# A change to a kernel

A Trainium2 kernel in Tile for eight cores. Each change is traced through the code before it is run; then its result is given, and at the end why.

## The inputs

From the reference program:

~~~python
D_MODEL = 2048
BATCH = 1
SEQ = 512
DEPTH = 1
CHUNK = 64
N_META = 16
D_RWKV = 1024
RWKV_HEAD = 64
N_RWKV_HEADS = D_RWKV // RWKV_HEAD
D_DECAY_LORA = 64
D_AAA_LORA = 64
D_CONV = 1024
CONV_GROUP = 64
CONV_WIDTH = 3
RMS_EPS = 1e-6
LNX_EPS = 64e-5
RW_COLS = 4 * D_RWKV + D_DECAY_LORA + D_AAA_LORA
CV_COLS = 4 * D_CONV
IN_COLS = RW_COLS + CV_COLS
D_MIX = D_RWKV + D_CONV
kernel_name = "hymba_rwkv7_shortconv_block"
_drawn_inputs = setup_float32
def setup_float32(seed: int = 0) -> dict:
    key = jax.random.key(0)
    ks = jax.random.split(key, 20)
    f32 = jnp.float32
    x = jax.random.normal(ks[0], (BATCH, SEQ, D_MODEL), f32)
    meta_tokens = jax.random.normal(ks[1], (N_META, D_MODEL), f32)
    norm_in_g = 1.0 + 0.05 * jax.random.normal(ks[2], (DEPTH, D_MODEL), f32)
    w_in = jax.random.normal(ks[3], (DEPTH, D_MODEL, IN_COLS), f32) * D_MODEL ** -0.5
    mu_shift = jax.random.uniform(ks[4], (DEPTH, RW_COLS), f32)
    w0 = jax.random.uniform(ks[5], (DEPTH, D_RWKV), f32, minval=-6.0, maxval=1.0)
    w_lora_up = jax.random.normal(ks[6], (DEPTH, D_DECAY_LORA, D_RWKV), f32) * D_DECAY_LORA ** -0.5
    a0 = 0.1 * jax.random.normal(ks[7], (DEPTH, D_RWKV), f32)
    a_lora_up = jax.random.normal(ks[8], (DEPTH, D_AAA_LORA, D_RWKV), f32) * D_AAA_LORA ** -0.5
    k_k = 0.85 + 0.05 * jax.random.normal(ks[9], (DEPTH, D_RWKV), f32)
    k_a = 1.0 + 0.05 * jax.random.normal(ks[10], (DEPTH, D_RWKV), f32)
    r_k = 0.1 * jax.random.normal(ks[11], (DEPTH, N_RWKV_HEADS, RWKV_HEAD), f32)
    lnx_g = 1.0 + 0.05 * jax.random.normal(ks[12], (DEPTH, D_RWKV), f32)
    lnx_b = 0.01 * jax.random.normal(ks[13], (DEPTH, D_RWKV), f32)
    conv_w = jax.random.normal(ks[14], (DEPTH, CONV_WIDTH, D_CONV), f32) * CONV_WIDTH ** -0.5
    w_out = jax.random.normal(ks[15], (DEPTH, D_MIX, D_MODEL), f32) * D_MIX ** -0.5
    norm_f_g = 1.0 + 0.05 * jax.random.normal(ks[16], (D_MODEL,), f32)
    return {"x": x, "meta_tokens": meta_tokens, "norm_in_g": norm_in_g, "w_in": w_in,
            "mu_shift": mu_shift, "w0": w0, "w_lora_up": w_lora_up, "a0": a0,
            "a_lora_up": a_lora_up, "k_k": k_k, "k_a": k_a, "r_k": r_k,
            "lnx_g": lnx_g, "lnx_b": lnx_b, "conv_w": conv_w, "w_out": w_out,
            "norm_f_g": norm_f_g}
def setup_float32(seed=0):
    import zlib
    import numpy as np
    out = dict(_drawn_inputs(seed))
    spreads = {}
    factors = {'w_lora_up': 3.754,
     'a0': 5.063,
     'k_k': 12.272,
     'k_a': 3.761,
     'lnx_g': 3.981,
     'lnx_b': 28.445}
    for name, (base, spread) in spreads.items():
        noise = np.random.default_rng([zlib.crc32(name.encode()), seed]).standard_normal(out[name].shape)
        drawn = base * np.exp(spread * noise) if base else spread * noise
        out[name] = __import__('jax').numpy.asarray(drawn.astype(out[name].dtype))
    for name, factor in factors.items():
        out[name] = (out[name] * factor).astype(out[name].dtype)
    return out
def setup_inputs():
    return {k: jnp.asarray(v).astype(jnp.bfloat16) for k, v in setup_float32(0).items()}
~~~

## The kernel

This version passes the check below. Lines that stand in the diff are not repeated here, as marked.

~~~python
import numpy as np
import ml_dtypes
from concourse import mybir
import concourse.bass as bass
from concourse.libnrt import PhysicalAddress, get_dma_mask_from_physical
SH = ("core_a", "core_b", "hbm")
GROUPS = [list(range(8))]
BF = mybir.dt.bfloat16
F32 = mybir.dt.float32
AF = mybir.ActivationFunctionType
ALU = mybir.AluOpType
L, NM, D = 528, 16, 2048
HL = 264
def input_shard_spec():
    return {
        "w0": (None, SH), "a0": (None, SH), "k_k": (None, SH), "k_a": (None, SH),
        "r_k": (None, SH, None), "lnx_g": (None, SH), "lnx_b": (None, SH),
        "conv_w": (None, None, SH), "w_lora_up": (None, None, SH), "a_lora_up": (None, None, SH),
        "w_out": (None, None, SH), "norm_f_g": (SH,),
    }
def _consts():
    c = {}
    i64 = np.zeros((128, 64)); cen = np.zeros((128, 64)); mn = np.zeros((128, 128)); mb = np.zeros((128, 64)); mi = np.zeros((128, 64))
    t = np.arange(64)
    for h in range(2):
        for s in range(64):
            p = 64 * h + s
            i64[p, s] = 1
            cen[p, :] = -1.0 / 64
            cen[p, s] += 1
            mn[p, :64] = -1.0 * (t < s); mn[p, 64:] = -1.0 * (s < t)
            mb[p] = s < t
            mi[p] = s <= t
    c["i64"] = i64; c["cen"] = cen; c["mn"] = mn; c["mb"] = mb; c["mi"] = mi
    bo = np.zeros((128, 128)); bo[:64, :64] = 1; bo[64:, 64:] = 1
    c["bones"] = bo; c["bmean"] = bo / 64
    off, cur = {}, 0
    for k, v in c.items():
        off[k] = (cur, v.shape[1]); cur += v.shape[1]
    return np.concatenate(list(c.values()), 1), off
def _select():
    s = np.zeros((8, 82, 66 + 32))
    for r in range(8):
        for t in range(66):
            s[r, t if (r or t >= 16) else 66 + t, t] = 1
        s[r, :32, 66:] = np.eye(32)
    return s.reshape(8 * 82, 98)
def _peer(arm, r):
    node_base = arm.logical - arm.logical % 8
    for q in range(8):
        pa = PhysicalAddress.from_phys(arm.pa.host_device_id * 8 + q, node_id=arm.node_id_4)
        if pa.to_logical() == node_base + r:
            return pa
def kernel(tc, ins, outs):
    nc = tc.nc
    V, S, P, T = nc.vector, nc.scalar, nc.gpsimd, nc.tensor
    pid = nc.partition_id()
    out = outs[0]
    x, meta, w_in = ins["x"][0], ins["meta_tokens"], ins["w_in"][0]
    cst, off = _consts()
    cdram = nc.inline_tensor(cst.astype(ml_dtypes.bfloat16), name="cst_tab")
    sdram = nc.inline_tensor(_select().astype(ml_dtypes.bfloat16), name="sel_tab")
    from contextlib import ExitStack
    with ExitStack() as es:
        sb = es.enter_context(tc.sbuf_pool(name="sb", bufs=1))
# ... lines 66 to 71 stand in the diff
            return pp.tile(shape, dt, name=name, tag="pp")
        def pbank(name, shape, tag, dt=F32):
            return pr.tile(shape, dt, name=name, tag=tag)
        def after(late, *early):
            for e in early:
                tc.add_manual_dep(late.ins, e.ins.name, mybir.DependencyInfo(mybir.DependencyClass.NoSync, mybir.DependencyReason.DATA), reason="order")
        LNEXP, EXPTANH = "natural_log_exp_and_others", "exp_and_others"
        S.preload_act_table_set(LNEXP)
        warm = tl("warm", [128, 256])
        V.memset(warm[:], 1.0)
        pwm = pslot("pwm", [128, 2, 512])
        for i in range(16):
            T.matmul(pwm[:, i % 2, 0:256], lhsT=warm[:, 0:128], rhs=warm[:], start=True, stop=True)
        xm = tl("xm", [82, D])
        sel = tl("sel", [82, 98])
        prg = tl("prg", [16, 128])
        prow = tl("prow", [16, 128])
        ct = tl("ct", [128, cst.shape[1]])
        C = {k: ct[:, o:o + n] for k, (o, n) in off.items()}
        dma = nc.sync.dma_start
        wv = w_in.rearrange("(k p) c -> p k c", p=128)
        colbase = {"r": 0, "k": 1024, "v": 2048, "g": 3072, "Bg": 4224, "Cg": 5248, "hc": 6272, "gc": 7296}
        wt = {}
        mine = tl("mine", [128, 16, 66]); zsb = tl("zsb", [128, 66])
        def loadw(j, gate=None):
            wt[j] = wk.tile([128, 16, 128], BF, name=f"w_{j}", tag="w", bufs=5)
# ... lines 98 to 130 stand in the diff
            dma(out=gf[:], in_=ins["norm_f_g"][:].unsqueeze(0).to_broadcast([128, 256]))
        wo = tl("wo", [128, 16, 256])
        xres = tl("xres", [128, 4, 256])
        gf = tl("gf", [128, 256])
        agh = [tl(f"agh{j}", [128, 8, 4, 66]) for j in range(4)]
        agz = tl("agz", [128, 8, 66])
        mix, ag = {}, {}
        MK = [("c", 0), ("c", 1), ("r", 0), ("r", 1)]
        for b, hf in MK:
            mix[b, hf] = tl(f"mix{b}{hf}", [128, 256])
            ag[b, hf] = tl(f"ag{b}{hf}", [128, 8, 256])
        gb = tl("gb", [128, 4, 8, 258], mybir.dt.uint16)
        gbB, gbF = gb[:].bitcast(BF), gb[:].bitcast(F32)
        cc = es.enter_context(tc.collective(replica_groups=GROUPS, sems=13,
                                            shared_outs=[t[:] for t in agh] + [agz[:]] + [ag[k][:] for k in MK] + [gb[:]]))
        sem = dict(zip(["h0", "h1", "h2", "h3", "z"] + MK + [0, 1, 2, 3], cc.sems))
        def gather(key, dst, src):
            inc = cc.remote_dma_broadcast_einops(dst, src, remote_sem=sem[key], repeat="R p f -> S p R f")
            cc.wait_inc(sem[key], inc, acquire=[dst])
        epsb = tl("epsb", [128, 3], F32)
        V.memset(epsb[:, 0:1], 1e-6)
        V.memset(epsb[:, 1:2], 64e-5)
        V.memset(epsb[:, 2:3], 12.0 * float(np.log(2.0)))
        eps_in, eps_ln, b_kk = epsb[:, 0:1], epsb[:, 1:2], epsb[:, 2:3]
        smask = tl("smask", [128, L])
        P.memset(smask[:], 1.0)
        P.memset(smask[:, 0:1], 0.0)
        P.memset(smask[:, 16:L:64], 0.0)
        ss = tl("ss", [82, 2], F32)
        junk = tl("junk", [128, 2, 1024])
        S.activation(junk[0:82, 0], xm[:, 0:1024], AF.Square, accum_out=ss[:, 0:1])
        V.scalar_tensor_tensor(junk[0:82, 1], in0=xm[:, 1024:2048], scalar=1.0, in1=xm[:, 1024:2048], op0=ALU.mult, op1=ALU.mult, accum_out=ss[:, 1:2])
        sbias = tl("sbias", [82, 1], F32)
        V.tensor_scalar(sbias[:], ss[:, 1:2], 1.0 / D, 1e-6, op0=ALU.mult, op1=ALU.add)
        rs = tl("rs", [82, 1], F32)
        S.activation(rs[:], ss[:, 0:1], AF.Ln, scale=1.0 / D, bias=sbias[:])
        S.activation(rs[:], rs[:], AF.Exp, scale=-0.5)
        dh = tl("dh", [82, 66]); dl = tl("dl", [82, 66])
        V.tensor_scalar(dh[:], sel[:, 0:66], rs[:], None, op0=ALU.mult)
        V.scalar_tensor_tensor(dl[:], in0=sel[:, 0:66], scalar=rs[:], in1=dh[:], op0=ALU.mult, op1=ALU.subtract)
        psg = pbank("psg", [128, 16], "b2", BF)
        T.transpose(psg[:], prg[:], sel[0:16, 66:82])
        gin = tl("gin", [128, 16], F32)
        V.tensor_copy(gin[:], psg[:])
        for j in range(4):
            pt = pr.tile([128, 4, 66], F32, name="xp", tag=["a1", "b1", "a2", "b2"][j])
            for kk in range(4):
                k = 4 * j + kk
                T.matmul(pt[:, kk], lhsT=xm[:, 128 * k:128 * k + 128], rhs=dh[:], start=True, stop=False)
                T.matmul(pt[:, kk], lhsT=xm[:, 128 * k:128 * k + 128], rhs=dl[:], start=False, stop=True)
            if j != 1:
                V.tensor_tensor(mine[:, 4 * j:4 * j + 4], in0=pt[:], in1=gin[:, 4 * j:4 * j + 4].unsqueeze(2).to_broadcast([128, 4, 66]), op=ALU.mult)
            else:
                for kk in range(4):
# ... lines 185 to 190 stand in the diff
        V.tensor_copy(prm[:], pst[:])
        col = lambda j: prm[:, j:j + 1]
        mu1 = tl("mu1", [128, 5], F32)
        V.tensor_scalar(mu1[:], prm[:, 0:5], -1.0, 1.0, op0=ALU.mult, op1=ALU.add)
        hw = tl("hw", [128, 4], F32)
        V.tensor_scalar(hw[:], prm[:, 5:9], 0.5, None, op0=ALU.mult)
        ka1 = tl("ka1", [128, 1], F32)
# ... lines 198 to 221 stand in the diff
            n2 = pbank("n2", [128, HL], ("a1", "b1")[a])
            T.matmul(n2[:], lhsT=C["bones"], rhs=sq[:, sl], start=True, stop=True)
            V.tensor_scalar(n2s[:, sl], n2[:], 1e-24, None, op0=ALU.max)
# ... lines 225 to 243 stand in the diff
            for a in range(2):
                sl = slice(a * HL, (a + 1) * HL)
# ... lines 246 to 251 stand in the diff
        cum = tl("cum", [128, L], F32)
        V.tensor_tensor_scan(cum[:], smask[:], lw[:], 0.0, op0=ALU.mult, op1=ALU.add)
        Pb = tl("Pb", [128, L + 2])
        V.memset(Pb[:, 0:1], 1.0)
        S.activation(Pb[:, 1:L + 1], cum[:], AF.Exp)
        Pn = tl("Pn", [128, L])
        S.activation(Pn[:], cum[:], AF.Exp, scale=-1.0)
        PC = tl("PC", [128, 9], F32)
        S.activation(PC[:], cum[:, 15:L:64], AF.Exp)
        kPe = tl("kPe", [128, L])
        V.tensor_scalar(kPe[:], Pb[:, 0:L], col(7), None, op0=ALU.mult)
        V.tensor_copy(kPe[:, 16:L:64], col(7).to_broadcast([128, 8]))
        aa = tl("aa", [128, L]); fk = tl("fk", [128, L]); kaP = tl("kaP", [128, L]); fkP = tl("fkP", [128, L])
        V.tensor_scalar(aa[:], tha[:], 0.5, 0.5, op0=ALU.mult, op1=ALU.add)
        V.scalar_tensor_tensor(kaP[:], in0=aa[:], scalar=col(7), in1=Pn[:], op0=ALU.mult, op1=ALU.mult)
        V.tensor_scalar(fk[:], tha[:], hw[:, 3:4], ka1[:], op0=ALU.mult, op1=ALU.add)
        V.tensor_tensor(fkP[:], in0=fk[:], in1=Pn[:], op=ALU.mult)
        al = tl("al", [128, L]); be = tl("be", [128, L]); ka = tl("ka", [128, L])
        V.tensor_tensor(al[:], in0=kr[:], in1=kPe[:], op=ALU.mult)
        V.tensor_tensor(be[:], in0=kr[:], in1=kaP[:], op=ALU.mult)
        V.tensor_tensor(ka[:], in0=kt[:], in1=fkP[:], op=ALU.mult)
        hs = lambda h, n: slice(64 * h, 64 * h + n)
        class Grp:
            def __init__(g, gi, t0, n, c, tags):
                g.gi, g.t0, g.n, g.c, g.tags = gi, t0, n, c, tags
                g.ci = {0: 0, 1: 1, 2: 5}[gi]
                g.steps = 3 if gi == 2 else n
                g.rows = [hs(0, c), hs(1, c)] if c < 64 else [slice(0, 128)]
            def t(g, q):
                return slice(g.t0 + q * g.c, g.t0 + (q + 1) * g.c)
            def ps(g, nm, shape, w):
                return pr.tile(shape, F32, name=nm, tag=g.tags[w])
            def sbt(g, nm, shape, bufs=1):
                return wk.tile(shape, BF, name=f"{nm}_{g.gi}", bufs=bufs)
            def each(g, fn):
                for q in range(g.n):
                    for h in range(2):
                        fn(q, hs(h, g.c), hs(h, 64))
            def inverse(g):
                n, c = g.n, g.c
                pN = g.ps("pN", [128, 2, n, c], 0)
                def f(q, o, ch):
                    T.matmul(pN[o, 0, q], lhsT=al[ch, g.t(q)], rhs=be[ch, g.t(q)], start=True, stop=True)
                    T.matmul(pN[o, 1, q], lhsT=be[ch, g.t(q)], rhs=al[ch, g.t(q)], start=True, stop=True)
                g.each(f)
                PQ = g.sbt("PQ", [128, 2, n, c], 2)
                mn = C["mn"].rearrange("p (a b) -> p a b", a=2)
# ... lines 299 to 305 stand in the diff
                    T.matmul(pb_[o, q], lhsT=ka[ch, g.t(q)], rhs=al[ch, g.t(q)], start=True, stop=True)
                    T.matmul(pk[o, q], lhsT=ka[ch, g.t(q)], rhs=C["i64"][ch, :], start=True, stop=True)
                g.each(f)
                g.B3 = g.sbt("B3", [128, n, c])
                R = g.sbt("R", [128, n, c], 2)
                g.tr = g.sbt("tr", [128, 4, n, 64])
                for rw in g.rows:
                    m = rw.stop - rw.start
                    V.tensor_tensor(R[rw], in0=PQ[rw, 1], in1=C["i64"][rw, 0:c].unsqueeze(1).to_broadcast([m, n, c]), op=ALU.add)
# ... lines 315 to 328 stand in the diff
                        T.matmul(pn[o, 0, q], lhsT=PQ[o, 1, q], rhs=PQ[o, 0, q], start=True, stop=True)
# ... lines 330 to 355 stand in the diff
                    S.activation(LV[rw], lv[rw], AF.Copy)
                yield
                pw = g.ps("pw", [128, 2, n, 64], 0)
                def f(q, o, ch):
                    T.matmul(pw[o, 0, q], lhsT=g.R[o, q], rhs=g.tr[o, 0, q], start=True, stop=True)
                    T.matmul(pw[o, 1, q], lhsT=g.R[o, q], rhs=LV[o, q], start=True, stop=True)
                g.each(f)
                g.WU = g.sbt("WU", [128, 2, n, 64])
                for rw in g.rows:
                    V.tensor_scalar(g.WU[rw, 0], pw[rw, 0], -1.0, None, op0=ALU.mult)
                    S.activation(g.WU[rw, 1], pw[rw, 1], AF.Copy, scale=-1.0)
                yield
                if g.gi:
                    pg = g.ps("pg", [128, n, 64], 1)
                    g.each(lambda q, o, ch: T.matmul(pg[ch, q], lhsT=g.WU[o, 0, q], rhs=g.tr[o, 1, q], start=True, stop=True))
                    g.GT = g.sbt("GT", [128, n, 64])
                    V.tensor_tensor(g.GT[:], in0=pg[:], in1=C["i64"].unsqueeze(1).to_broadcast([128, n, 64]), op=ALU.add)
                g.pS = g.ps("pS", [128, n, 64], 0)
                def f(q, o, ch):
                    if q == g.steps:
                        return
                    T.matmul(g.pS[ch, q], lhsT=g.tr[o, 2, q], rhs=g.tr[o, 3, q], start=True, stop=False)
                    T.matmul(g.pS[ch, q], lhsT=g.tr[o, 1, q], rhs=g.WU[o, 1, q], start=False, stop=True)
                g.each(f)
# ... lines 380 to 400 stand in the diff
                def f(q, o, ch):
                    T.matmul(pX[o, 0, q], lhsT=ka[ch, g.t(q)], rhs=rho[ch, g.t(q)], start=True, stop=True)
                    T.matmul(pX[o, 1, q], lhsT=be[ch, g.t(q)], rhs=rho[ch, g.t(q)], start=True, stop=True)
                g.each(f)
                X = g.sbt("X", [128, 2, n, c])
                V.tensor_tensor(X[:], in0=pX[:], in1=C["mi"].unsqueeze(1).unsqueeze(1).to_broadcast([128, 2, n, c]), op=ALU.mult)
                yield
                pq = g.ps("pq", [128, n, c], 1)
                def f(q, o, ch):
                    T.matmul(pq[ch, q], lhsT=g.WU[o, 0, q], rhs=X[o, 1, q], start=True, stop=True)
                g.each(f)
                Q = g.sbt("Q", [128, n, c])
# ... lines 413 to 475 stand in the diff
            S.activation(rsb[:], rst[:], AF.Exp, scale=-0.5)
            yn = wk.tile([128, 256], BF, name="yn")
            V.tensor_tensor(yn[:], in0=ysb[:, sl], in1=rsb[:], op=ALU.mult)
# ... lines 479 to 490 stand in the diff
                for r in range(8):
                    for i2 in range(2):
                        T.matmul(po[2 * hf + i2][:], lhsT=ag[b, hf][:, r, 128 * i2:128 * i2 + 128], rhs=wo[:, r + (8 if b == "c" else 0), :],
                                 start=(b, r) == ("r", 0), stop=(b, r) == ("c", 7))
        for i in range(4):
            hh = wk.tile([128, 256], F32, name="hh")
            V.tensor_tensor(hh[:], in0=po[i][:], in1=xres[:, i, :], op=ALU.add)
            S.activation(junk[:, 0, 0:256], hh[:], AF.Square, accum_out=gbF[:, i, 0, 128:129])
            V.tensor_tensor(gbB[:, i, 0, 0:256], in0=hh[:], in1=gf[:], op=ALU.mult)
            for arm in tc.SwitchCoreId([mybir.EngineType.Pool], n=128):
                me = arm.logical % 8
                dst = _peer(arm, 0)
                if me:
                    cc.remote_dma(gb[:, i, me, :], gb[:, i, 0, :], remote_sem=sem[i], pid=dst.pnc, routing_id=dst.rid,
                                  dma_engine_mask=get_dma_mask_from_physical(arm.pa.phys, dst.phys))
                else:
                    tot = sum(bin(get_dma_mask_from_physical(_peer(arm, r).phys, dst.phys)).count("1") for r in range(1, 8))
                    cc.wait_entry_barrier(synchronizes=[gb[:]])
                    cc.wait_inc(sem[i], tot, acquire=[gb[:, i]])
        for i in range(4):
            s8 = wk.tile([128, 1], F32, name="s8")
            V.reduce_sum(s8[:], gbF[:, i, :, 128], axis=mybir.AxisListType.X)
            S.activation(s8[:], s8[:], AF.Ln, scale=1.0 / D, bias=eps_in)
            S.activation(s8[:], s8[:], AF.Exp, scale=-0.5)
            ot = wk.tile([128, 8, 256], BF, name="ot")
            V.tensor_scalar(ot[:], gbB[:, i, :, 0:256], s8[:], None, op0=ALU.mult)
            nc.sync.dma_start(out=out[0, 128 * i:128 * i + 128, :], in_=ot[:].rearrange("p a b -> p (a b)"))
~~~

## The check

Each version is built for the chip and then run in the instruction-level simulator with its race detector on. The run must end, and the outputs must be finite and agree with the reference within bounds. A version can fail by a data race, a semaphore race, a deadlock, NaN or inf, wrong values, a read of memory that it has not written, or a refusal by the build. The simulator fills memory that was never written with NaN and refuses most reads of bytes that still belong to an earlier tile. Tile gives a tile its slot at its first write; tiles of one tag take their slots in the order in which the code first writes them, while other ready work may be reordered; a deadlock over slots is found when the kernel is built.

## Change 1, to the kernel above

~~~diff
--- before.py
+++ after.py
@@ -66,6 +66,7 @@
         wk = es.enter_context(tc.sbuf_pool(name="wk", bufs=2))
         pp = es.enter_context(tc.psum_pool(name="pp", bufs=2))
         pr = es.enter_context(tc.psum_pool(name="pr", bufs=1))
+        es.enter_context(tc.manual_schedule(engines={mybir.EngineType.PE}))
         def tl(name, shape, dt=BF):
             return sb.tile(shape, dt, name=name)
         def pslot(name, shape, dt=F32):
@@ -98,33 +99,36 @@
             if gate is not None:
                 V.tensor_copy(wt[j][0:1, 0, 0:1], gate)
             dma(out=wt[j][:], in_=wv[:, :, 4096:4224] if j == "lo" else wv[:, :, bass.ds(pid * 128 + colbase[j], 128)])
-        dma(out=xm[66:82, :], in_=meta[:, :])
-        dma(out=prg[:], in_=ins["norm_in_g"][0].rearrange("(k c) -> k c", c=128))
+        sdma, gdma = S.dma_start, P.dma_start
+        V.memset(prow[:], 0.0)
         dma(out=xm[16:66, :], in_=x[bass.ds(pid * 66, 50), :])
+        sdma(out=xm[66:82, :], in_=meta[:, :])
+        sdma(out=prg[:], in_=ins["norm_in_g"][0].rearrange("(k c) -> k c", c=128))
         before = nc.s_assert_within(pid * 66 - ((pid + 7) >> 3) * 16, 0, 446, skip_runtime_bounds_check_because="66 r - 16 for r in 1..7, 0 for r = 0")
         dma(out=xm[0:16, :], in_=x[bass.ds(before, 16), :])
+        sdma(out=prow[4:5, :], in_=ins["mu_shift"][:, 4096:4224])
         dma(out=sel[:], in_=sdram[bass.ds(pid * 82, 82), :])
+        sdma(out=prow[5:6, :], in_=ins["w0"][:, :])
+        dma(out=prow[0:4, :], in_=ins["mu_shift"][0, 0:4096].rearrange("(j c) -> j c", j=4)[:, bass.ds(pid * 128, 128)])
         loadw("k")
-        dma(out=ct[:], in_=cdram[:, :])
+        gdma(out=prow[9:10, :], in_=ins["r_k"][:].rearrange("a h n -> a (h n)"))
+        gdma(out=prow[10:11, :], in_=ins["lnx_g"][:, :])
+        gdma(out=prow[11:12, :], in_=ins["lnx_b"][:, :])
+        gdma(out=prow[12:15, :], in_=ins["conv_w"][0])
+        for j, nm in enumerate(["a0", "k_k", "k_a"]):
+            dma(out=prow[6 + j:7 + j, :], in_=ins[nm][:, :])
         lup = tl("lup", [128, 128])
         dma(out=lup[0:64, :], in_=ins["w_lora_up"][0])
         dma(out=lup[64:128, :], in_=ins["a_lora_up"][0])
-        V.memset(prow[:], 0.0)
-        dma(out=prow[4:5, :], in_=ins["mu_shift"][:, 4096:4224])
-        for j, nm in enumerate(["w0", "a0", "k_k", "k_a"]):
-            dma(out=prow[5 + j:6 + j, :], in_=ins[nm][:, :])
-        dma(out=prow[0:4, :], in_=ins["mu_shift"][0, 0:4096].rearrange("(j c) -> j c", j=4)[:, bass.ds(pid * 128, 128)])
-        dma(out=prow[9:10, :], in_=ins["r_k"][:].rearrange("a h n -> a (h n)"))
-        dma(out=prow[10:11, :], in_=ins["lnx_g"][:, :])
-        dma(out=prow[11:12, :], in_=ins["lnx_b"][:, :])
-        dma(out=prow[12:15, :], in_=ins["conv_w"][0])
+        dma(out=ct[:], in_=cdram[:, :])
         def late_loads():
             loadw("v", mine[0:1, 15, 0:1])
             loadw("lo")
             loadw("r")
+            loadw("g")
         def later_loads():
-            loadw("g", zsb[0:1, 0:1])
-            for j in ["gc", "hc", "Cg", "Bg"]:
+            loadw("gc", zsb[0:1, 0:1])
+            for j in ["hc", "Cg", "Bg"]:
                 loadw(j)
             dma(out=wo[:], in_=ins["w_out"][0].rearrange("(k p) c -> p k c", p=128))
             dma(out=xres[:], in_=x.rearrange("(i p) c -> p i c", p=128)[:, :, bass.ds(pid * 256, 256)])
@@ -185,6 +189,68 @@
                     S.activation(mine[:, 4 * j + kk], pt[:, kk], AF.Copy, scale=gin[:, 4 * j + kk:4 * j + kk + 1])
             gather(f"h{j}", agh[j][:].rearrange("p r k t -> p r (k t)"), mine[:, 4 * j:4 * j + 4].rearrange("p k t -> p (k t)"))
         late_loads()
+        h2 = lambda ap: ap.rearrange("p (a b) -> p a b", a=2)
+        class Fill:
+            todo, ps, k = [], None, 0
+        def fill(n):
+            for _ in range(n):
+                if not Fill.todo:
+                    return
+                j, done = Fill.todo[0]
+                if Fill.ps is None:
+                    Fill.ps, Fill.k = pslot("psp", [128, 2, 512]), 0
+                k = Fill.k
+                for a in range(2):
+                    T.matmul(Fill.ps[:, a, 0:HL].rearrange("p (r t) -> p r t", r=4), lhsT=wt[j][:, k, :], rhs=agh[k // 4][:, 4 * a:4 * a + 4, k % 4, :],
+                             start=k == 0, stop=k == 15)
+                Fill.k += 1
+                if Fill.k == 16:
+                    ps, Fill.ps = Fill.ps[:, :, 0:HL], None
+                    Fill.todo.pop(0)
+                    done(ps)
+        def shift(j, src, mi):
+            t1 = wk.tile([128, L + 2], BF, name="t1")
+            V.memset(t1[:, 0:1], 0.0)
+            S.activation(h2(t1[:, 1:L + 1]), src, AF.Copy, scale=col(mi))
+            o = p_[j]
+            V.scalar_tensor_tensor(h2(o[:]), in0=src, scalar=mu1[:, mi:mi + 1], in1=h2(t1[:, 0:L]), op0=ALU.mult, op1=ALU.add)
+            return o
+        p_ = {j: tl(f"p_{j}", [128, L]) for j in ("lo", "k", "v", "r", "g")}
+        kt, v_, r_, g_, lo = p_["k"], p_["v"], p_["r"], p_["g"], p_["lo"]
+        sq = tl("sq", [128, L]); rho = tl("rho", [128, L]); kp = tl("kp", [128, L]); rk1 = tl("rk1", [128, 512])
+        tg = tl("tg", [128, 512]); sg = tl("sg", [128, 512])
+        tgc = tl("tgc", [128, L]); sgc = tl("sgc", [128, L]); hc = tl("hc", [128, L]); u = tl("u", [128, L])
+        c1 = tl("c1", [128, 512]); c2 = tl("c2", [128, L])
+        marks = {}
+        def done_k(ps):
+            shift("k", ps, 1)
+            S.activation(sq[:], kt[:], AF.Square, scale=col(7))
+        def done_r(ps):
+            shift("r", ps, 0)
+        def done_g(ps):
+            shift("g", ps, 3)
+            marks["g"] = S.activation(tg[:], g_[:, 16:L], AF.Tanh, scale=0.5)
+            V.tensor_scalar(tg[:], tg[:], 0.5, 0.5, op0=ALU.mult, op1=ALU.add)
+            V.tensor_tensor(sg[:], in0=tg[:], in1=g_[:, 16:L], op=ALU.mult)
+        def done_gc(ps):
+            marks["gc"] = S.activation(h2(tgc[:]), ps, AF.Tanh, scale=0.5)
+            V.scalar_tensor_tensor(h2(sgc[:]), in0=h2(tgc[:]), scalar=1.0, in1=ps, op0=ALU.add, op1=ALU.mult)
+        def done_hc(ps):
+            S.activation(h2(hc[:]), ps, AF.Copy)
+        def done_Cg(ps):
+            V.tensor_tensor(h2(u[:]), in0=h2(hc[:]), in1=ps, op=ALU.mult)
+            V.tensor_scalar(c1[:], u[:, 16:L], cwh[:, 2:3], None, op0=ALU.mult)
+            V.scalar_tensor_tensor(c1[:], in0=u[:, 15:L - 1], scalar=cwh[:, 1:2], in1=c1[:], op0=ALU.mult, op1=ALU.add)
+            V.scalar_tensor_tensor(c1[:], in0=u[:, 14:L - 2], scalar=cwh[:, 0:1], in1=c1[:], op0=ALU.mult, op1=ALU.add)
+            V.tensor_tensor(c2[:, 16:L], in0=c1[:], in1=sgc[:, 16:L], op=ALU.mult)
+        def done_Bg(pbg):
+            V.tensor_tensor(mix["c", 0][:, 0:248], in0=c2[:, 16:264], in1=pbg[:, 0, 16:264], op=ALU.mult)
+            V.tensor_tensor(mix["c", 0][:, 248:256], in0=c2[:, 264:272], in1=pbg[:, 1, 0:8], op=ALU.mult)
+            gather(("c", 0), ag["c", 0][:], mix["c", 0][:])
+            V.tensor_tensor(mix["c", 1][:], in0=c2[:, 272:528], in1=pbg[:, 1, 8:264], op=ALU.mult)
+            gather(("c", 1), ag["c", 1][:], mix["c", 1][:])
+        Fill.todo = [("k", done_k), ("v", lambda ps: shift("v", ps, 2)), ("r", done_r), ("g", done_g), ("gc", done_gc), ("hc", done_hc), ("Cg", done_Cg), ("Bg", done_Bg)]
+        fill(12)
         prm = tl("prm", [128, 16], F32)
         pst = pbank("pst", [128, 16], "a1", BF)
         T.transpose(pst[:], prow[:], sel[0:16, 66:82])
@@ -198,24 +264,7 @@
         V.tensor_scalar(ka1[:], prm[:, 8:9], -0.5, 1.0, op0=ALU.mult, op1=ALU.add)
         cwh = tl("cwh", [128, 3], F32)
         V.tensor_scalar(cwh[:], prm[:, 12:15], 0.5, None, op0=ALU.mult)
-        h2 = lambda ap: ap.rearrange("p (a b) -> p a b", a=2)
-        def proj(j):
-            ps = pslot("psp", [128, 2, 512])
-            for k in range(16):
-                for a in range(2):
-                    T.matmul(ps[:, a, 0:HL].rearrange("p (r t) -> p r t", r=4), lhsT=wt[j][:, k, :], rhs=agh[k // 4][:, 4 * a:4 * a + 4, k % 4, :],
-                             start=k == 0, stop=k == 15)
-            return ps[:, :, 0:HL]
-        def shift(j, src, mi):
-            t1 = wk.tile([128, L + 2], BF, name="t1")
-            V.memset(t1[:, 0:1], 0.0)
-            S.activation(h2(t1[:, 1:L + 1]), src, AF.Copy, scale=col(mi))
-            o = tl(f"p_{j}", [128, L])
-            V.scalar_tensor_tensor(h2(o[:]), in0=src, scalar=mu1[:, mi:mi + 1], in1=h2(t1[:, 0:L]), op0=ALU.mult, op1=ALU.add)
-            return o
-        kt = shift("k", proj("k"), 1)
-        sq = tl("sq", [128, L])
-        S.activation(sq[:], kt[:], AF.Square, scale=col(7))
+        fill(4 + 7)
         n2s = tl("n2s", [128, L], F32)
         for a in range(2):
             sl = slice(a * HL, (a + 1) * HL)
@@ -225,19 +274,22 @@
         S.activation(n2s[:], n2s[:], AF.Ln, scale=float(2.0 ** 24))
         ri = tl("ri", [128, L])
         ri_i = S.activation(ri[:], n2s[:], AF.Exp, scale=-0.5, bias=b_kk)
-        after(S.preload_act_table_set(EXPTANH), ri_i)
+        pre2 = S.preload_act_table_set(EXPTANH)
+        after(pre2, ri_i)
         kr = tl("kr", [128, L])
         V.tensor_tensor(kr[:], in0=kt[:], in1=ri[:], op=ALU.mult)
-        pz = pbank("pz", [128, 66], "a1")
+        fill(4)
+        pz = pbank("pz", [128, 66], "a2")
         for k in range(16):
             T.matmul(pz[:], lhsT=wt["lo"][:, k, :], rhs=mine[:, k], start=k == 0, stop=k == 15)
         S.activation(zsb[:], pz[:], AF.Copy)
+        gather("z", agz[:], zsb[:])
         later_loads()
-        gather("z", agz[:], zsb[:])
+        fill(5 + 16)
         agzf = agz[:].rearrange("p r t -> p (r t)")
-        lo = shift("lo", h2(agzf), 4)
+        shift("lo", h2(agzf), 4)
         tw = tl("tw", [64, L])
-        S.activation(tw[:], lo[0:64, :], AF.Tanh)
+        after(S.activation(tw[:], lo[0:64, :], AF.Tanh), pre2)
         th = tl("th", [128, L], F32)
         tha = tl("tha", [128, L])
         for rows, src, dst, bi, tags in ((slice(0, 64), tw[:], th, 0, ("a2", "b2")), (slice(64, 128), lo[64:128, :], tha, 1, ("a1", "b1"))):
@@ -246,6 +298,7 @@
                 ps = pbank("pup", [128, HL], tags[a])
                 T.matmul(ps[:], lhsT=lup[rows, :], rhs=src[:, sl], start=True, stop=True)
                 S.activation(dst[:, sl], ps[:], AF.Tanh, scale=0.5, bias=hw[:, bi:bi + 1])
+        fill(18)
         c5 = float(0.5 * np.exp(-0.5))
         lw = tl("lw", [128, L], F32)
         V.tensor_scalar(lw[:], th[:], -c5, -c5, op0=ALU.mult, op1=ALU.add)
@@ -299,7 +352,6 @@
                 for rw in g.rows:
                     m = rw.stop - rw.start
                     V.tensor_tensor(PQ[rw], in0=pN[rw], in1=mn[rw, :, 0:c].unsqueeze(2).to_broadcast([m, 2, n, c]), op=ALU.mult)
-                yield
                 pB = g.ps("pB", [128, 512], 1)
                 pb_ = pB[:, 0:n * c].rearrange("p (a b) -> p a b", a=n); pk = pB[:, 256:256 + n * 64].rearrange("p (a b) -> p a b", a=n)
                 def f(q, o, ch):
@@ -315,14 +367,7 @@
                     V.tensor_tensor(g.B3[rw], in0=pb_[rw], in1=C["mb"][rw, 0:c].unsqueeze(1).to_broadcast([m, n, c]), op=ALU.mult)
                     S.activation(g.tr[rw, 2], pk[rw], AF.Copy)
                 yield
-                p4 = g.ps("p4", [128, 2, n, 64], 1)
-                for w, src in enumerate([al, be]):
-                    g.each(lambda q, o, ch: T.matmul(p4[o, w, q], lhsT=src[ch, g.t(q)], rhs=C["i64"][ch, :], start=True, stop=True))
-                for rw in g.rows:
-                    S.activation(g.tr[rw, 0:2], p4[rw], AF.Copy)
-                yield
-                m_ = 2
-                while m_ < c:
+                def square(PQ, m_):
                     kk = 2 if 2 * m_ < c else 1
                     pn = g.ps("pn", [128, 2, n, c], 0)
                     def f(q, o, ch):
@@ -330,26 +375,37 @@
                         if kk == 2:
                             T.matmul(pn[o, 1, q], lhsT=PQ[o, 0, q], rhs=PQ[o, 1, q], start=True, stop=True)
                     g.each(f)
-                    PQ = g.sbt("PQ", [128, 2, n, c], 2)
+                    Pm = g.sbt("PQ", [128, 2, n, c], 2)
                     for rw in g.rows:
-                        S.activation(PQ[rw, 0:kk], pn[rw, 0:kk], AF.Copy)
+                        S.activation(Pm[rw, 0:kk], pn[rw, 0:kk], AF.Copy)
+                    return Pm
+                PQ = square(PQ, 2)
+                p4 = g.ps("p4", [128, 2, n, 64], 1)
+                for w, src in enumerate([al, be]):
+                    g.each(lambda q, o, ch: T.matmul(p4[o, w, q], lhsT=src[ch, g.t(q)], rhs=C["i64"][ch, :], start=True, stop=True))
+                for rw in g.rows:
+                    V.tensor_copy(g.tr[rw, 0:2], p4[rw])
+                yield
+                m_ = 2
+                while m_ < c:
+                    Pn_ = square(PQ, 2 * m_) if 2 * m_ < c else None
                     pR = g.ps("pR", [128, n, c], 1)
                     g.each(lambda q, o, ch: T.matmul(pR[o, q], lhsT=PQ[o, 0, q], rhs=R[o, q], start=True, stop=True))
                     Rn = g.sbt("R", [128, n, c], 2)
                     for rw in g.rows:
                         V.tensor_tensor(Rn[rw], in0=pR[rw], in1=R[rw], op=ALU.add)
-                    R = Rn
+                    R, PQ = Rn, Pn_
                     m_ *= 2
                     yield
                 g.R = R
             def values(g):
                 n, c = g.n, g.c
-                pv = g.ps("pv", [128, 512], 1)
-                tv = pv[:, 0:n * 64].rearrange("p (a b) -> p a b", a=n)
-                lv = pv[:, 256:256 + n * 64].rearrange("p (a b) -> p a b", a=n)
+                tv = g.ps("tv", [128, n, 64], 1)
                 g.each(lambda q, o, ch: T.matmul(tv[o, q], lhsT=v_[ch, g.t(q)], rhs=C["cen"][ch, :], start=True, stop=True))
                 for rw in g.rows:
                     S.activation(g.tr[rw, 3], tv[rw], AF.Copy)
+                yield
+                lv = g.ps("lv", [128, n, 64], 1)
                 LV = g.sbt("LV", [128, n, 64])
                 g.each(lambda q, o, ch: T.matmul(lv[o, q], lhsT=g.B3[o, q], rhs=g.tr[o, 3, q], start=True, stop=True))
                 for rw in g.rows:
@@ -380,21 +436,17 @@
                 g.Dp = wk.tile([128, n, 64], F32, name=f"Dp_{g.gi}", bufs=1)
                 V.tensor_tensor(g.Dp[:, 0:g.steps], in0=g.pS[:, 0:g.steps], in1=PC[:, g.ci:g.ci + g.steps].unsqueeze(2).to_broadcast([128, g.steps, 64]), op=ALU.mult)
                 yield
-            def chain(g, Sp, ci):
-                g.S = [Sp]
-                for q in range(g.steps):
-                    Sn = tl(f"S{ci + q}", [128, 64])
-                    if Sp is None:
-                        V.tensor_copy(Sn[:], g.Dp[:, q])
-                    else:
-                        pc = g.ps("pc", [128, 64], 0)
-                        for h in range(2):
-                            ch = hs(h, 64)
-                            T.matmul(pc[ch], lhsT=g.GT[ch, q], rhs=Sp[ch], start=True, stop=True)
-                        V.scalar_tensor_tensor(Sn[:], in0=pc[:], scalar=PC[:, ci + q:ci + q + 1], in1=g.Dp[:, q], op0=ALU.mult, op1=ALU.add)
-                    Sp = Sn
-                    g.S.append(Sp)
-                return Sp
+            def step(g, q, Sp):
+                Sn = tl(f"S{g.ci + q}", [128, 64])
+                if Sp is None:
+                    V.tensor_copy(Sn[:], g.Dp[:, q])
+                else:
+                    pc = g.ps("pc", [128, 64], 0)
+                    for h in range(2):
+                        ch = hs(h, 64)
+                        T.matmul(pc[ch], lhsT=g.GT[ch, q], rhs=Sp[ch], start=True, stop=True)
+                    V.scalar_tensor_tensor(Sn[:], in0=pc[:], scalar=PC[:, g.ci + q:g.ci + q + 1], in1=g.Dp[:, q], op0=ALU.mult, op1=ALU.add)
+                return Sn
             def outputs(g):
                 n, c = g.n, g.c
                 pX = g.ps("pX", [128, 2, n, c], 1)
@@ -413,63 +465,58 @@
                 V.tensor_tensor(Q[:], in0=pq[:], in1=rho[:, g.t0:g.t0 + n * c].rearrange("p (a b) -> p a b", a=n), op=ALU.add)
                 yield
                 g.py = g.ps("py", [128, n, c], 1)
-                def f(q, o, ch):
-                    T.matmul(g.py[ch, q], lhsT=g.tr[o, 3, q], rhs=X[o, 0, q], start=q == 0, stop=False)
-                    T.matmul(g.py[ch, q], lhsT=g.WU[o, 1, q], rhs=X[o, 1, q], start=False, stop=False)
-                    T.matmul(g.py[ch, q], lhsT=g.S[q][ch], rhs=Q[ch, q], start=False, stop=q == n - 1)
-                g.each(f)
-                yield
-        def lockstep(*gens):
+                for q in range(n):
+                    for h in range(2):
+                        o, ch = hs(h, c), hs(h, 64)
+                        T.matmul(g.py[ch, q], lhsT=g.tr[o, 3, q], rhs=X[o, 0, q], start=True, stop=False)
+                        T.matmul(g.py[ch, q], lhsT=g.WU[o, 1, q], rhs=X[o, 1, q], start=False, stop=False)
+                        T.matmul(g.py[ch, q], lhsT=states[g.ci + q - 1][ch], rhs=Q[ch, q], start=False, stop=True)
+                sl = slice(256 * g.gi - 256, 256 * g.gi)
+                S.activation(ysq[:, sl], g.py[:].rearrange("p a b -> p (a b)"), AF.Square)
+                V.tensor_copy(ysb[:, sl], g.py[:].rearrange("p a b -> p (a b)"))
+                yield
+        def lockstep(n, *gens):
             gens = list(gens)
             while gens:
                 gens = [g for g in gens if next(g, 0) != 0]
+                fill(n)
         g0 = Grp(0, 0, 1, 16, ("a2", "b2")); g1 = Grp(1, 16, 4, 64, ("a1", "b1")); g2 = Grp(2, 272, 4, 64, ("a2", "b2"))
-        v_ = shift("v", proj("v"), 2)
-        lockstep(g0.inverse(), g1.inverse(), g2.inverse())
-        lockstep(g0.values(), g1.values(), g2.values())
-        S0 = g0.chain(None, 0)
-        S1 = g1.chain(S0, 1)
-        g2.chain(S1, 5)
-        r_ = shift("r", proj("r"), 0)
-        rho = tl("rho", [128, L])
+        ysq = tl("ysq", [128, 512]); ysb = tl("ysb", [128, 512])
+        lockstep(1, g0.inverse(), g1.inverse(), g2.inverse())
         V.tensor_tensor(rho[:], in0=r_[:], in1=Pb[:, 1:L + 1], op=ALU.mult)
-        kp = tl("kp", [128, L]); rk1 = tl("rk1", [128, 512])
+        lockstep(2, g0.values(), g1.values(), g2.values())
         P.tensor_tensor(kp[:], in0=kt[:], in1=fk[:], op=ALU.mult)
-        lockstep(g1.outputs(), g2.outputs())
-        ysq = tl("ysq", [128, 512]); ysb = tl("ysb", [128, 512])
-        for hf, g in enumerate((g1, g2)):
-            sl = slice(256 * hf, 256 * hf + 256)
-            S.activation(ysq[:, sl], g.py[:].rearrange("p a b -> p (a b)"), AF.Square)
-            V.tensor_copy(ysb[:, sl], g.py[:].rearrange("p a b -> p (a b)"))
+        states = [g0.step(0, None)]
+        o1, o2 = g1.outputs(), g2.outputs()
+        for q in range(4):
+            states.append(g1.step(q, states[-1]))
+            if q == 0:
+                next(o1)
+            elif q == 1:
+                next(o2)
+            elif q == 2:
+                next(o1)
+            else:
+                next(o2)
+            fill(1)
         V.scalar_tensor_tensor(rk1[:], in0=r_[:, 16:L], scalar=col(9), in1=kp[:, 16:L], op0=ALU.mult, op1=ALU.mult)
+        for q in range(3):
+            states.append(g2.step(q, states[-1]))
+            if q == 0:
+                next(o1)
+            fill(2)
+        next(o2)
         pbn = pbank("pbn", [128, 512], "a1")
         T.matmul(pbn[:], lhsT=C["bones"], rhs=rk1[:], start=True, stop=True)
         bon = tl("bon", [128, 512])
         V.tensor_tensor(bon[:], in0=pbn[:], in1=v_[:, 16:L], op=ALU.mult)
-        g_ = shift("g", proj("g"), 3)
-        tg = tl("tg", [128, 512]); sg = tl("sg", [128, 512])
-        tg_i = S.activation(tg[:], g_[:, 16:L], AF.Tanh, scale=0.5)
-        V.tensor_scalar(tg[:], tg[:], 0.5, 0.5, op0=ALU.mult, op1=ALU.add)
-        V.tensor_tensor(sg[:], in0=tg[:], in1=g_[:, 16:L], op=ALU.mult)
-        psc = proj("gc")
-        tgc = tl("tgc", [128, L]); sgc = tl("sgc", [128, L])
-        tgc_i = S.activation(h2(tgc[:]), psc, AF.Tanh, scale=0.5)
-        V.scalar_tensor_tensor(h2(sgc[:]), in0=h2(tgc[:]), scalar=1.0, in1=psc, op0=ALU.add, op1=ALU.mult)
-        hc = tl("hc", [128, L])
-        S.activation(h2(hc[:]), proj("hc"), AF.Copy)
-        u = tl("u", [128, L])
-        V.tensor_tensor(h2(u[:]), in0=h2(hc[:]), in1=proj("Cg"), op=ALU.mult)
-        c1 = tl("c1", [128, 512]); c2 = tl("c2", [128, L])
-        V.tensor_scalar(c1[:], u[:, 16:L], cwh[:, 2:3], None, op0=ALU.mult)
-        V.scalar_tensor_tensor(c1[:], in0=u[:, 15:L - 1], scalar=cwh[:, 1:2], in1=c1[:], op0=ALU.mult, op1=ALU.add)
-        V.scalar_tensor_tensor(c1[:], in0=u[:, 14:L - 2], scalar=cwh[:, 0:1], in1=c1[:], op0=ALU.mult, op1=ALU.add)
-        V.tensor_tensor(c2[:, 16:L], in0=c1[:], in1=sgc[:, 16:L], op=ALU.mult)
         P.memset(gbF, 0.0)
         pre3 = S.preload_act_table_set(LNEXP)
-        after(pre3, tgc_i, tg_i)
+        after(pre3, marks["g"], marks["gc"])
         for hf in range(2):
+            fill(4)
             sl = slice(256 * hf, 256 * hf + 256)
-            pv = pbank("pv", [128, 256], ("a1", "a2")[hf])
+            pv = pbank("pv", [128, 256], ("b1", "b2")[hf])
             T.matmul(pv[:], lhsT=C["bmean"], rhs=ysq[:, sl], start=True, stop=True)
             rst = wk.tile([128, 256], F32, name="rst"); rsb = wk.tile([128, 256], BF, name="rsb")
             after(S.activation(rst[:], pv[:], AF.Ln, bias=eps_ln), pre3)
@@ -479,12 +526,7 @@
             V.scalar_tensor_tensor(yn[:], in0=yn[:], scalar=col(10), in1=bon[:, sl], op0=ALU.mult, op1=ALU.add)
             V.scalar_tensor_tensor(mix["r", hf][:], in0=yn[:], scalar=col(11), in1=sg[:, sl], op0=ALU.add, op1=ALU.mult)
             gather(("r", hf), ag["r", hf][:], mix["r", hf][:])
-        pbg = proj("Bg")
-        V.tensor_tensor(mix["c", 0][:, 0:248], in0=c2[:, 16:264], in1=pbg[:, 0, 16:264], op=ALU.mult)
-        V.tensor_tensor(mix["c", 0][:, 248:256], in0=c2[:, 264:272], in1=pbg[:, 1, 0:8], op=ALU.mult)
-        gather(("c", 0), ag["c", 0][:], mix["c", 0][:])
-        V.tensor_tensor(mix["c", 1][:], in0=c2[:, 272:528], in1=pbg[:, 1, 8:264], op=ALU.mult)
-        gather(("c", 1), ag["c", 1][:], mix["c", 1][:])
+        fill(1000)
         po = [pr.tile([128, 256], F32, name=f"po{i}", tag=["a1", "b1", "a2", "b2"][i]) for i in range(4)]
         for b in ("r", "c"):
             for hf in range(2):
~~~

### Trace

1. Hunks in order.
- PE enters `manual_schedule`.
- Input loads are spread over the sync, ACT and Pool queues. The `prow` memset moves first. `loadw("g")` goes into `late_loads`, and the `zsb` gate moves to `gc`.
- `Fill`/`fill` replaces `proj`; `done_*` callbacks and `p_` tiles are created early.
- `fill(12)`, `fill(11)`, `fill(4)`, `fill(21)` and `fill(18)` are placed. `pz` moves from `a1` to `a2`, `gather("z")` goes before `later_loads`, and `pre2` orders `tw`.
- `inverse` uses `square`, one squaring ahead.
- `values` splits `pv` into `tv` and `lv`.
- `chain` becomes `step`. `outputs` reads `states`, changes the flags of `py`, and writes `ysq`, `ysb`.
- The tail interleaves steps, outputs and fills. `pv` moves to `b1`, `b2`. The conv gathers come from `done_Bg`.

2. Loads. Does every `prow` row still get its own data? `V.memset(prow[:], 0.0)` comes first in code. Rows 0:4, 4, 5, 6 to 8 (`6 + j` over a0, k_k, k_a), 9, 10, 11 and 12:15 follow, and row 15 stays zero. The order between the memset and DMAs on three queues is a tracked write-after-write on one tile. `xm` rows 0:16, 16:66 and 66:82 are all covered. None of the DMAs casts or transposes, so each queue may issue them.

3. Weight slots, tag `w`, `bufs=5`. The first five are k, v, lo, r, g. `gc`, `hc`, `Cg`, `Bg` need four releases. In PE order, k's last read is fill step 16, `pz` reads lo after step 27, v ends at 32 and r at 48. `gc` is first read at step 65, `hc` at 81, `Cg` at 97, `Bg` at 113. Can pinned PE order hold a matmul in front of the release it needs? No: all four releases come by step 48, before step 65. Sync-queue loads behind a blocked slot are `wo`, `xres`, `gf`, read only at the end.

4. Does PE wait on a gather that itself needs PE? Steps 1 to 16 of fill need `agh[0..3]`, whose `mine` sources come from `pt` matmuls earlier in PE order. `gather("z")` needs `pz`, which comes after step 27. The first reader of `agz` is the `lo` shift, and its PE consumers (`pup`) come after `fill(5 + 16)`. No cycle, and every core follows the same gather order: h0..h3, z, r0, r1, c0, c1.

5. Callbacks and their names. The running count is 12, 23, 27, 48, 66. `done_k` fires at 16, inside `fill(4 + 7)`, after `prm`, `mu1` and `cwh` exist; `fill(12)` stops short of it. v fires at 32 and r at 48, before `lo` uses its shift; g fires at 64. The inverse lockstep: g1 yields after B3, after p4 and at m_ = 2, 4, 8, 16, 32, so 7 times, plus one closing round: 8 fills, 74. `values` has four yields and a closing round: 5 rounds of 2, 84, so `done_gc` fires at 80. Then 4 and 6 give 94, before `after(pre3, marks["g"], marks["gc"])`. Both marks exist. `hc` ends at 96, and `fill(1000)` finishes `Cg` and `Bg` at 112 and 128.

6. PSUM for fill. `[128, 2, 512]` F32 is 2 banks; two slots take 4, and the four `pr` tags take the other 4. Other matmuls now run between two k of one group. Could their `start=True` clear the group's bits? The Trainium skill's PSUM page says `first_mm` clears the whole bank over the written quadrants; halves a = 0 and 1 lie in separate banks, and the interleaved tiles lie in `pr` banks. Each next `psp` waits for release of the one two back, whose reader was emitted in its `done`.

7. `inverse`. For c = 64, `square(PQ, 2)` gives the second power. Trip m_ = 2 squares with 4 and multiplies R by the old PQ. Trip m_ = 8 calls `square(PQ, 16)` with kk = 2. Trip m_ = 16 calls `square(PQ, 32)`: kk = 1, and reads indices 0 and 1 of the result of 16, both written. Trip m_ = 32 has `Pn_ = None` and reads `PQ[o, 0]` only. For c = 16, `square(PQ, 8)` has kk = 1 and trip 8 reads index 0. With `bufs=2`, the third PQ needs the first, whose readers are R's initial add and `square(PQ, 2)`; the fourth needs the second, last read by trip 2's `pR`. All are earlier in code.

8. g0 and g2 share `a2`, `b2`. Does any PSUM tile survive a yield? `pN`, `pB`, `pn`, `p4`, `pR`, `tv`, `lv` and `pw` are read out before their yields; `pS` is read by `Dp` before its yield. Removing the yield after `PQ` only lengthens the stage. The new `V.tensor_copy` from `p4` reads PSUM and writes SBUF, legal for VectorE.

9. `states`. Before the loop it is [S0]; g1 adds indices 1 to 4, g2 adds 5 to 7. `o1`'s third stage runs after g2's step 0: `states[g.ci + q - 1]` with ci = 1 reads 0..3. `o2`'s runs after three steps: ci = 5 reads 4..7. S names 0, 1..4, 5..7 are distinct. PC columns are 1..4 and 5..7, as in `chain`. Slices `256 * g.gi - 256` are 0:256 and 256:512, which cover both tiles.

10. `py` flags. Does `start=True` at every q spoil q - 1? It clears bits, not data. All three matmuls for (q, h) are adjacent and q - 1 is finished. The two h outputs lie in partitions 0-63 and 64-127, different quadrants. The TensorE page states that matmuls complete in program order, and PE's stream is pinned. The sums are right.

11. Late tags. `pc` uses `a1`/`a2` and `pX`, `pq`, `py` use `b1`/`b2`, each read within its own call, so a held `pX` never blocks a step. `pbn` takes `a1` after g1's last `pc`. `pv` takes `b1`, `b2` after `py`'s two readers. Those two readers share a bank on ACT and VectorE, and Tile serializes a same-bank pair. `po` then takes all four.

12. Tables. Tanh for `tw` is tied after `pre2`; g and gc Tanh are tied before `pre3`, and Ln after it. `done_g` has no explicit edge from `pre2`. Could it come early? Its projection completes at PE step 64, behind the `pup` matmuls fed by `tw`, which follows `pre2`. That closes it.

13. SBUF. The same tile names exist, only declared earlier; `LV`, PQ and R keep their sizes, so growth is nil.

14. Forecast: no fault follows from the printed lines. The riskiest new access is the `states` read in `outputs` from hand-ordered steps, closed by the three-step loop preceding `next(o2)`. The remaining doubt is how pinned PE order combines with slot allocation, where every release traced precedes its need. A pass is expected.

Verdict before the run: it passes the check (chance of passing: 77 in 100).

### Result

The version passed the check.

## Why change 1 passed

A near version deadlocked:

~~~text
concourse.bass_interp.DeadlockException: Deadlock detected!
Tile pv_1055 (needed by I-1056, InstMatmult from kernel.py::406) is waiting for a slot of tag 'b2' of pool 'pr' (bufs=1); all of that tag's slots are held by pv_1040.
If the tiles on a line above must be live at the same time, raise bufs= for their tag or give some of them another tag.
Core 0, ins I-1057, InstMatmult from kernel.py::406 deadlocked waiting for instruction I-1056, InstMatmult from kernel.py::406 to start in instruction I-1057
Core 0, ins I-1058, InstMatmult from kernel.py::406 deadlocked waiting for instruction I-1056, InstMatmult from kernel.py::406 to start in instruction I-1058
[cut]
~~~

From that version to this one:

~~~diff
--- before.py
+++ after.py
@@ -401,11 +401,10 @@
             def values(g):
                 n, c = g.n, g.c
-                pv = g.ps("pv", [128, 512], 1)
-                tv = pv[:, 0:n * 64].rearrange("p (a b) -> p a b", a=n)
-                lv = pv[:, 256:256 + n * 64].rearrange("p (a b) -> p a b", a=n)
+                tv = g.ps("tv", [128, n, 64], 1)
                 g.each(lambda q, o, ch: T.matmul(tv[o, q], lhsT=v_[ch, g.t(q)], rhs=C["cen"][ch, :], start=True, stop=True))
                 for rw in g.rows:
                     S.activation(g.tr[rw, 3], tv[rw], AF.Copy)
                 yield
+                lv = g.ps("lv", [128, n, 64], 1)
                 LV = g.sbt("LV", [128, n, 64])
                 g.each(lambda q, o, ch: T.matmul(lv[o, q], lhsT=g.B3[o, q], rhs=g.tr[o, 3, q], start=True, stop=True))
~~~

The risk is a PSUM tile of `pr` (`bufs=1`) held across a `yield`. `g0` has tags `("a2", "b2")` and so has `g2`, and `lockstep` emits a stage of `g0`, then `g1`, then `g2`. `manual_schedule` pins PE to that order.

The near version put `tv` and `lv` in one tile `pv`, with the new `yield` between them. `g0`'s `pv` took `b2` and could be released only after its `lv` matmuls and their ACT reader, one round later. `g2`'s `tv` matmuls, earlier in PE order, needed `b2` too. The message shows this: `pv_1055`, needed by I-1056, waits for tag `b2`, held by `pv_1040`. The message names no group, but counting from the hunk header, line 406 is the `tv` matmul line of `values`. There only `g0` and `g2` use `b2`, and `g0` comes first, so the holder is `g0`'s tile and the waiter `g2`'s.

This version writes `tv = g.ps("tv", [128, n, 64], 1)`, reads it with `S.activation(g.tr[rw, 3], tv[rw], AF.Copy)` before the `yield`, and allocates `lv` after it. Each tile is finished within its stage, so `g2` finds `b2` released. The kernel before the change kept both halves in `pv`, with no `yield` between them.

The deciding rule comes from the code and the message: one slot per tag, released after the last access, which must not stand behind the waiter in pinned order.

On a chip. No chip run of this version is shown, and a pass in the simulator leaves that open.

The trace in hindsight. The forecast was right. Step 8 decided it: it asked whether any PSUM tile survives a yield and listed `tv` and `lv` as read out first, which is what the near version's failure turns on. Step 14 named the `states` reads as riskiest instead, which are sound. Recounted: fills reach 12, 23, 27, 48, 66, then 74, 84, 88 and 94, with callbacks at 16, 32, 48, 64, 80, 96, 112 and 128. The result settles the doubt about pinned PE order with slot allocation, for the build and the simulator.

To carry over. When a kernel pins PE order and runs generators in lockstep that share a PSUM tag with `bufs=1`, check every added `yield` for a tile written before it and used after it. Splitting that tile, so that each part is read before its own yield, frees the slot for the other group.
